# A change to a kernel

A Trainium2 kernel in raw Bass. Each change is traced through the code before it is run; then its result is given, and at the end why.

## The inputs

From the reference program:

~~~python
D_MODEL = 1024
BATCH = 1
SEQ = 256
DEPTH = 2
D_MIX = D_MODEL
S5_WIDTH = D_MIX // 2
S5_GROUP_CH = 16
S5_GROUPS = S5_WIDTH // S5_GROUP_CH
S5_STATE = 64
S5_CHUNK = 128
GLA_WIDTH = D_MIX - S5_WIDTH
GLA_HEADS = 4
GLA_DK = GLA_WIDTH // 2
GLA_HEAD_K = GLA_DK // GLA_HEADS
GLA_HEAD_V = GLA_WIDTH // GLA_HEADS
GLA_GATE_RANK = 16
GLA_GATE_TAU = 16.0
GLA_CHUNK = 64
IN_SPLITS = (S5_WIDTH, S5_WIDTH + GLA_DK, S5_WIDTH + 2 * GLA_DK, S5_WIDTH + 2 * GLA_DK + GLA_WIDTH, S5_WIDTH + 2 * GLA_DK + 2 * GLA_WIDTH)
IN_COLS = S5_WIDTH + 2 * GLA_DK + 2 * GLA_WIDTH + GLA_GATE_RANK
D_FF = 7 * D_MODEL // 2
N_EXPERTS = 8
TOP_K = 2
N_DENSE = (DEPTH + 1) // 2
N_MOE = DEPTH // 2
DN_ALPHA = (2.0 * DEPTH) ** 0.25
DN_BETA = (8.0 * DEPTH) ** -0.25
N_MOD = 6
MOD_STD = 0.1
LN_EPS = 1e-5
RMS_EPS = 1e-6
CHUNK = 64
Q_BLOCK = 128
N_MEM = 256
EPS = 1e-6
DA_HEADS = 4
DA_DIM = 64
DA_VDIM = 2 * DA_DIM
SB_HEADS = 4
SB_DIM = 64
MLA_HEADS = 4
MLA_NOPE = 64
MLA_ROPE = 32
MLA_V = 64
def setup_inputs(seed=0):
    out = dict(first_inputs(seed))
    for name, value in second_inputs(seed + 1).items():
        if name != "x":
            out[name + "_2"] = value
    return out
def setup_inputs(seed=0):
    import zlib
    import numpy as np
    out = dict(_drawn_inputs(seed))
    spreads = {}
    factors = {'mod_b': 2.893,
     's5_lam_re': 64.0,
     's5_lam_im': 40.216,
     's5_log_dt': 4.942,
     's5_b_re': 25.698,
     's5_b_im': 45.076,
     's5_c_re': 8.0,
     's5_c_im': 20.488,
     's5_b_glu': 8.0,
     'gla_b_alpha': 8.0,
     'gla_head_gain': 4.893,
     'moe_b_router': 3.514,
     'mix_norm_g_2': 3.693,
     'da_q_norm_g_2': 8.0,
     'da_k_norm_g_2': 8.0,
     'da_lambda_2': 2.681,
     'da_subln_g_2': 8.0,
     'sb_out_g_2': 8.0,
     'mla_cq_norm_g_2': 8.0,
     'mla_ckv_norm_g_2': 6.389,
     'mla_q_norm_g_2': 8.0,
     'mla_k_norm_g_2': 8.0,
     'mla_out_g_2': 8.0,
     'memx_norm_g_2': 8.0,
     'mem_norm_g_2': 8.0,
     'mem_q_norm_g_2': 8.0,
     'mem_k_norm_g_2': 8.0,
     'ffn_norm_g_2': 3.627}
    for name, (base, spread) in spreads.items():
        noise = np.random.default_rng([zlib.crc32(name.encode()), seed]).standard_normal(out[name].shape)
        drawn = base * np.exp(spread * noise) if base else spread * noise
        out[name] = jnp.asarray(drawn.astype(out[name].dtype))
    for name, factor in factors.items():
        out[name] = (out[name] * factor).astype(out[name].dtype)
    return out
~~~

## The kernel

This version passes the check below. Parts that the changes do not touch are left out, as marked.

~~~python
import math
import numpy as np
import concourse.bass as bass
from concourse import mybir
from contextlib import ExitStack
F32 = mybir.dt.float32
F32R = mybir.dt.float32r
ALU = mybir.AluOpType
ACT = mybir.ActivationFunctionType
AX = mybir.AxisListType
ADD, SUB, MUL, MAX, MIN = ALU.add, ALU.subtract, ALU.mult, ALU.max, ALU.min
D, F, L = 1024, 3584, 2
NE = 8
ALPHA = (2.0 * L) ** 0.25
INC1, INC2 = 2064, 2720
NLEV = 6
RING, SLOT = 5, 2048
NCV, CV = 4, 1024
AR_N = 14848
MAGIC = 12582912.0
C1 = 6.28125
C2 = 2.0 * math.pi - 6.28125
PI_IN = 3.1415925
NEG = -1.0e30
K_ID, K_J, K_MASK = 0, 128, 256
K_IOTA = K_MASK + 7 * 128
K_OH = K_IOTA + 256
K_ROPE = K_OH + 384
K_GM = K_ROPE + 64
K_SB = K_GM + 2
K_ONE = K_SB + 128
K_UP = K_ONE + 128
K_N = K_UP + 128
def t5_buckets(rel):
    nb, exact = 16, 8
    n = np.abs(rel)
    big = exact + (np.log(np.maximum(n, 1).astype(np.float32) / np.float32(exact))
                   / np.float32(math.log(128 / exact)) * np.float32(nb - exact)).astype(np.int32)
    return (rel > 0).astype(np.int32) * nb + np.where(n < exact, n, np.minimum(big, nb - 1))
# ... lines 40 to 64 left out
    def __init__(self, eng, sem, step):
        self.eng, self.sem, self.step, self.val = eng, sem, step, 0
        self.cost, self.kind = (2.9 if step == 16 else 0.2), None
def flat(ws):
    for w in ws:
        if w is None:
            continue
        if isinstance(w, Node):
            yield w
        else:
            yield from flat(w)
class Queues:
    ENG = ("pe", "v", "a", "g", "sp")
    def __init__(self, nc, ctx, name="s_"):
        self.nc, self.ctx, self.name = nc, ctx, name
        self.sem = {e: ctx.enter_context(nc.semaphore(name + e)) for e in self.ENG}
        self.q = {e: [] for e in self.ENG}
        self.last = {e: None for e in self.ENG}
        self.held = {e: [] for e in self.ENG}
        self.nsem = 0
        self.parent = None
    def strand(self):
        s = Queues.__new__(Queues)
        s.nc, s.ctx, s.name, s.sem, s.parent = self.nc, self.ctx, self.name, self.sem, self
        s.q = {e: [] for e in self.ENG}
        s.last = dict(self.last)
        s.held = {e: list(self.held[e]) for e in self.ENG}
        return s
# ... lines 93 to 96 left out
        kind = None
# ... lines 98 to 128 left out
    def new_sem(self):
        if self.parent is not None:
            return self.parent.new_sem()
        self.nsem += 1
        return self.ctx.enter_context(self.nc.semaphore(f"{self.name}d{self.nsem}"))
    def op(self, e, fn, *ws):
        n = Node(e, self.sem[e], 1)
        waits = list(flat(ws)) + self.held[e]
        self.held[e] = []
        if e != "pe" and self.last[e] is not None:
            waits.append(self.last[e])
        self.last[e] = n
        self.q[e].append((fn, waits, n))
        return n
    def place(self, e, *ws):
        n = Node(e, self.sem[e], 1)
        self.q[e].append([None, list(flat(ws)), n])
        self.last[e] = n
        n.entry = self.q[e][-1]
        return n
    @staticmethod
    def fill(n, fn, *ws):
        n.entry[0] = fn
        n.entry[1].extend(flat(ws))
    def dma(self, e, sem, dst, src, *ws, **kw):
        n = Node(e, sem, 16)
        waits = list(flat(ws))
        if e != "sp":
            waits += self.held[e]
            self.held[e] = []
        self.q[e].append((lambda eng: eng.dma_start(dst, src, **kw), waits, n))
        return n
    def fence(self):
        ends = [self.last[e] for e in ("pe", "v", "a", "g") if self.last[e] is not None]
        for e in ("pe", "v", "a", "g"):
            self.held[e] = self.held[e] + ends
        return ends
    def optional(self, sub, flag, flag_node):
        ends = [self.last[e] for e in ("pe", "v", "a", "g") if self.last[e] is not None]
        for e in self.ENG:
            self.q[e].append(((sub, flag, flag_node), ends + [flag_node], Node(e, self.sem[e], 0)))
    def number(self):
        wanted = {id(w) for e in self.ENG for _, ws, _ in self.q[e] for w in ws}
        wanted |= {id(w) for w in self.last.values()}
        total = {}
        for e in self.ENG:
            for fn, _, n in self.q[e]:
                if fn is None:
                    n.val = total.get(id(n.sem), 0)
                elif n.step == 16 or id(n) in wanted:
                    total[id(n.sem)] = total.get(id(n.sem), 0) + n.step
                    n.val = total[id(n.sem)]
    def run(self, e, eng, known=None):
# ... lines 182 to 211 left out
        def _(eng):
            run("pe", eng)
        @block.vector
        def _(eng):
            run("v", eng)
        @block.scalar
        def _(eng):
            run("a", eng)
        @block.gpsimd
        def _(eng):
            run("g", eng)
        @block.sync
        def _(eng):
            run("sp", eng)
def build(nc, w, taps=(), stop=None):
    ctx = ExitStack()
    with ctx:
        main = Queues(nc, ctx)
        over = Queues(nc, ctx, "o_")
        class Q:
            now = main
            new_sem = staticmethod(lambda: Q.now.new_sem())
            op = staticmethod(lambda *a: Q.now.op(*a))
            dma = staticmethod(lambda *a, **k: Q.now.dma(*a, **k))
            fence = staticmethod(lambda: Q.now.fence())
        def sb(name, n):
            return ctx.enter_context(nc.sbuf_tensor(name, [128, n], F32))
        KC = sb("KC", K_N)
        X = sb("X", 2048)[:, :].rearrange("p (t n) -> p t n", t=2)
        H = sb("H", 2048)[:, :].rearrange("p (t n) -> p t n", t=2)
        def sbr(name, n):
            return ctx.enter_context(nc.sbuf_tensor(name, [128, n], F32R))[:, :]
        with nc.sbuf_tensor("HF", [128, 4096], F32) as HF:
            pass
        HTR = sbr("HTR", 4096).rearrange("p (z n) -> p z n", z=2)
        WH, WL = sbr("WH", NCV * CV), sbr("WL", NCV * CV)
        MOD = sb("MOD", 6144)
        ROWS = sb("ROWS", 4608)
        RG = sb("RG", RING * SLOT)
        PC = sb("PC", 128)[:, :].rearrange("p (n c) -> p n c", n=4)
        ST = sb("ST", 512)
        CB = sb("CB", 512)
        BLK = sb("BLK", 256)
        with nc.sbuf_tensor("AR", [128, AR_N], F32) as AR:
            pass
        ATR = sbr("ATR", 2048)
        sb("AR_rest", AR_N - 2048 - 2560)
        DER = sbr("DER", 2048)
        PTR = sbr("PTR", 512)
        PS = ctx.enter_context(nc.psum_tensor("PS", [128, 8, 512], F32))
        scratch = nc.dram_tensor("bias_scratch", (8, 384), F32, kind="Internal").ap()
        HT8 = tuple(HTR[:, z, :].rearrange("p (k n) -> p k n", k=8) for z in range(2))
        IDN = KC[:, K_ID:K_ID + 128]
        JM = KC[:, K_J:K_J + 128]
        def size(o):
            n = 1
            for d in o.shape[1:]:
                n *= d
            return n
        def took(n, cost, kind=None):
            n.cost, n.kind = cost, kind
            return n
        def V(fn, *ws):
            return Q.op("v", fn, *ws)
        def A(fn, *ws):
            return Q.op("a", fn, *ws)
        def G(fn, *ws):
            return Q.op("g", fn, *ws)
        def tt(o, a, b, op, *ws, eng="v"):
            return took(Q.op(eng, lambda e: e.tensor_tensor(o, a, b, op), *ws), 0.07 + size(o) / 960)
        def ts(o, a, s1, s2, op0, op1=None, *ws, eng="v"):
            if s2 is None:
                return took(Q.op(eng, lambda e: e.tensor_scalar(o, a, s1, None, op0), *ws), 0.07 + size(o) / 1900)
            return took(Q.op(eng, lambda e: e.tensor_scalar(o, a, s1, s2, op0, op1), *ws), 0.07 + size(o) / 1900)
        def stt(o, a, s, b, op0, op1, *ws):
            n = V(lambda e: e.scalar_tensor_tensor(out=o, in0=a, scalar=s, in1=b, op0=op0, op1=op1), *ws)
            return took(n, 0.07 + size(o) / 960)
        def red(o, a, op, *ws):
            return took(V(lambda e: e.tensor_reduce(out=o, in_=a, op=op, axis=AX.X), *ws), 0.07 + size(a) / 960)
        def cp(o, a, *ws, eng="v"):
            if eng == "a":
                return took(A(lambda e: e.activation(o, a, ACT.Copy), *ws), 0.1 + size(o) / 1200)
            return took(Q.op(eng, lambda e: e.tensor_copy(o, a), *ws), 0.07 + size(o) / 960)
        def act(o, a, f, *ws, bias=0.0, scale=1.0, acc=None):
            kind = {ACT.Copy: None, ACT.Square: None, ACT.Relu: None, ACT.Abs: None}.get(f, f)
            if acc is None:
                n = A(lambda e: e.activation(o, a, f, bias=bias, scale=scale), *ws)
                return took(n, 0.1 + size(o) / 1200, kind)
            return A(lambda e: e.activation(o, a, f, bias=bias, scale=scale, accum_out=acc), *ws)
        def rcp(o, a, *ws):
            return V(lambda e: e.reciprocal(o, a), *ws)
        def ms(o, val, *ws, eng="v"):
            return Q.op(eng, lambda e: e.memset(o, val), *ws)
        def mm(o, l, r, start, stop_, *ws):
            n = Q.op("pe", lambda e: e.matmul(o, l, r, start=start, stop=stop_), *ws)
            return took(n, 0.214 if size(r) <= 128 or r.dtype == F32R else size(r) / 600)
        def tr(o, a, perm, *ws):
            return Q.op("pe", lambda e: e.transpose(o, a, perm), *ws)
        free = [[] for _ in range(8)]
        def bank(b):
            ws, free[b] = free[b], []
            return PS[:, b, :], ws
        rot = [0]
        mine = [tuple(range(8))]
        def nextbank(banks=None):
            banks = banks or mine[0]
            rot[0] += 1
            b = banks[rot[0] % len(banks)]
            return b, *bank(b)
        ring_sem = [Q.new_sem() for _ in range(RING)]
        ring_use = [None] * RING
        ring_n = [0]
        part_n = [0]
        places = {}
        def reserve(i, pn):
            places[i] = (Q.now.place("a", pn), Q.now.place("v", pn), pn)
        class Part:
            def __init__(self, ring, kk, n, k0, ld, slot, last):
                self.ring, self.kk, self.n, self.k0, self.ld, self.slot, self.last = ring, kk, n, k0, ld, slot, last
            def begin(self):
                self.i = part_n[0]
                part_n[0] += 1
                b, m = self.i % NCV * CV, self.kk * self.n
                hi, lo = WH[:, b:b + m], WL[:, b:b + m]
                na, nv, _ = places.pop(self.i)
                src = self.ring
                Queues.fill(na, lambda e: e.activation(hi, src, ACT.Copy), self.ld)
                Queues.fill(nv, lambda e: e.tensor_tensor(lo, src, hi.bitcast(F32), SUB), na)
                if self.last:
                    ring_use[self.slot] = nv
                self.ready = nv
                self.hi = hi.rearrange("p (k n) -> p k n", k=self.kk)
                self.lo = lo.rearrange("p (k n) -> p k n", k=self.kk)
                return self
            def done(self, pn):
                reserve(self.i + NCV, pn)
        def load_raw(src, kt, n, use):
            kg = min(kt, SLOT // n)
            sv = src.rearrange("(k p) n -> p k n", p=128)
            for g in range(0, kt, kg):
                s = ring_n[0] % RING
                ring_n[0] += 1
                dst = RG[:, s * SLOT:s * SLOT + kg * n].rearrange("p (k n) -> p k n", k=kg)
                nd = Q.dma("sp", ring_sem[s], dst, sv[:, g:g + kg, :], ring_use[s])
                ring_use[s] = pn = use(g, dst, nd)
            return pn
        def hold_back():
            return [(i, places.pop(i)[2]) for i in sorted(places)]
        def resume(back):
            for i, pn in back:
                reserve(i, pn)
        def load(src, kt, n):
# ... lines 364 to 366 left out
            for g in range(0, kt, kg):
                kn = min(kg, kt - g)
                s = ring_n[0] % RING
                ring_n[0] += 1
                dst = RG[:, s * SLOT:s * SLOT + kn * n]
                nd = Q.dma("sp", ring_sem[s], dst.rearrange("p (k n) -> p k n", k=kn), sv[:, g:g + kn, :], ring_use[s])
                kk = min(kn, CV // n)
                for k in range(0, kn, kk):
                    m = min(kk, kn - k)
                    parts.append(Part(dst[:, k * n:(k + m) * n], m, n, g + k, nd, s, k + m >= kn))
            return parts
        def mm3(o, ah, al, bh, bl, start, stop_, *ws):
            mm(o, ah, bh, start, False, *ws)
            mm(o, ah, bl, False, False)
            return mm(o, al, bh, False, stop_)
        def halves(hi, lo, src, *ws):
            n1 = A(lambda e: e.activation(hi, src, ACT.Copy), *ws)
            return [n1, V(lambda e: e.tensor_tensor(lo, src, hi.bitcast(F32), SUB), n1, *ws)]
        def batch(pairs, *ws):
            s = Q.new_sem()
            n = None
            for dst, src in pairs:
                kw = {"allow_slow_non_contiguous": True} if src.ap[-1][0] != 1 else {}
                n = Q.dma("a", s, dst, src, *ws, **kw)
            return n
        out_nodes = []
        tapn = [0]
        def tap(name, ap):
            if name in taps:
                s = Q.new_sem()
                Q.fence()
                nd = Q.dma("a", s, taps[name], ap)
                out_nodes.append(nd)
                for e in ("pe", "v", "a", "g"):
                    Q.now.held[e] = Q.now.held[e] + [nd]
        def rowb(ap, n):
            return ap.partition_broadcast(128)
        cn = batch([(CB[:, 0:8], w["c"].rearrange("o (k p) -> p (o k)", p=128))])
        c0 = batch([(KC[:, :], w["consts"]), (CB[0:96, 128:256], w["mod_b"].rearrange("l (j p) -> (l j) p", p=128)),
                    (X, w["x"].rearrange("o (t p) n -> p (o t) n", p=128))])
        SMALL = sb("SMALL", 640)
        COL = SMALL[:, 0:8]
        ms(COL[:, 0:1], math.pi / 2)
        ms(COL[:, 1:2], 1.0)
        def sm(a, n):
            return SMALL[:, a:a + n]
        def rsqrt_(dst, src, scale, eps, n, *ws):
            m, t = ST[:, 0:n], ST[:, 64:64 + n]
            ts(m, src, scale, eps, MUL, ADD, *ws)
            n1 = act(t, m, ACT.Ln, Q.now.last["v"])
            n2 = act(dst, t, ACT.Exp, scale=-0.5)
            tt(t, dst, dst, MUL, n2)
            tt(t, t, m, MUL)
            ts(t, t, -0.5, 1.5, MUL, ADD)
            return tt(dst, dst, t, MUL)
        def rms(x, o, g, n, dd, gain, scr, st, ws=(), eng2="v", wg=()):
            m = 2 * n
            r = sm(st, m)
            for t in range(2):
                tt(scr[:, t], x[:, t], x[:, t], MUL, *ws)
                red(r[:, t * n:(t + 1) * n], scr[:, t], ADD)
            n3 = rsqrt_(r, r, 1.0 / dd, 1e-6, m)
            for t in range(2):
                rb = r[:, t * n:(t + 1) * n].unsqueeze(2).broadcast_to([128, n, dd])
                tt(o[:, t], x[:, t], rb, MUL)
                last = tt(o[:, t], o[:, t], gain, MUL, *wg)
            return last
        def hview(off, k):
            return tuple(HTR[:, z, off * 256:(off + k) * 256].rearrange("p (k n) -> p k n", k=k) for z in range(2))
        def transposes(src, nb, dst, ready, banks=(4, 5, 6, 7), width=128, perm=IDN, rev=False):
            last = []
            for k0 in range(0, nb, 2):
                kn = min(2, nb - k0)
                b, ps, ws = nextbank(banks)
                for k in range(kn):
                    for t in range(2):
                        c = (1 - t) if rev else t
                        pn = tr(ps[0:width, k * 256 + c * 128:k * 256 + c * 128 + 128],
                                src[:, t, (k0 + k) * width:(k0 + k + 1) * width], perm, ready, ws)
                sv = ps[0:width, 0:kn * 256].rearrange("p (k n) -> p k n", k=kn)
                if isinstance(dst, tuple):
# ... lines 448 to 452 left out
            return last
        def linear(xT, kt, wd, cols, ready, consume, banks=(4, 5, 6, 7)):
            xh, xl = xT
            for n0 in range(0, cols, 512):
# ... lines 457 to 469 left out
        def ffn(xT, ready, wg, wu, wd, nblk):
            xh, xl = xT
            SG = AR[:, 2048:3072].rearrange("p (t n) -> p t n", t=2)
            AC = AR[:, 3072:4096].rearrange("p (t n) -> p t n", t=2)
            AT = [ATR[:, z * 1024:(z + 1) * 1024].rearrange("p (k n) -> p k n", k=4) for z in range(2)]
            at_free, at_ready, ac_free = [None], [None, None], [None, None]
            first_ws = [bank(b)[1] for b in range(4)]
            def up(wx, n, b0):
                bk = [bank(b0), bank(b0 + 2)]
                for p in load(wx[:, n * 512:(n + 1) * 512], 8, 512):
                    p.begin()
                    for t in range(2):
                        tok = slice(t * 128, (t + 1) * 128)
                        for k in range(p.kk):
                            kk = p.k0 + k
                            pn = mm3(bk[t][0], xh[:, kk, tok], xl[:, kk, tok], p.hi[:, k, :], p.lo[:, k, :],
                                     kk == 0, kk == 7, ready, bk[t][1], p.ready)
                    p.done(pn)
                return bk[0][0], bk[1][0], pn
# ... lines 489 to 527 left out
        CW = SMALL[:, 256:272].rearrange("p (e t) -> p e t", t=2)
        RK = SMALL[:, 304:320].rearrange("p (e t) -> p e t", t=2)
        SEL = SMALL[:, 320:336].rearrange("p (t e) -> p t e", t=2)
        FLAG = ctx.enter_context(nc.sbuf_tensor("FLAG", [128, 1], mybir.dt.int32))[:, :]
        ACC = AR[:, 6400:8448].rearrange("p (t n) -> p t n", t=2)
        def moe(part, ready):
            nblk = 7
            SG = AR[:, 2048:3072].rearrange("p (u n) -> p u n", u=2)
            AC = AR[:, 3072:4096].rearrange("p (u n) -> p u n", u=2)
            AT = [ATR[:, z * 1024:(z + 1) * 1024].rearrange("p (u k n) -> p u k n", u=2, k=4) for z in range(2)]
            HE = [HTR[:, z, :].rearrange("p (u k n) -> p u k n", u=2, k=8) for z in range(2)]
            PP = AR[:, 4096:4608].rearrange("p (u t n) -> p u t n", u=2, t=2)
            GM = AR[:, 4608:5632].rearrange("p (g k n) -> p g k n", g=2, k=4)
            PT = PTR.rearrange("p (u n) -> p u n", u=2)
            DE = [DER[:, z * 1024:(z + 1) * 1024] for z in range(2)]
# ... lines 543 to 548 left out
            def choose(e):
                u = e % 2
                for t in range(2):
                    pp_ready[u] = ts(PP[:, u, t], slots, RK[:, e, t:t + 1], None, ALU.is_equal, None, ready, pp_free[u])
# ... lines 553 to 568 left out
            def put_back(e):
                u = e % 2
                ps, ws = bank(2)
                for t in range(2):
                    pn = tr(ps[:, t * 128:(t + 1) * 128], PP[:, u, t], IDN, pp_ready[u], ws)
                pp_free[u] = pn
                nd = cp(PT[:, u], ps[:, 0:256], pn, pt_free[u], eng="a")
                free[2] = [nd]
                pt_ready[u] = nd
            def results(e, pn):
                de_ready[0] = []
                for h in range(2):
                    c = slice(h * 512, (h + 1) * 512)
                    nd = halves(DE[0][:, c], DE[1][:, c], PS[:, h, :], pn, de_free[0])
                    de_ready[0].append(nd)
                    free[h] = nd
# ... lines 585 to 597 left out
            def down(j, e, n):
                bk = [bank(h) if n == 0 else (PS[:, h, :], None) for h in range(2)]
                for p in load(w["moe_w_down"][0, e][n * 512:(n + 1) * 512, :], 4, 1024):
                    p.begin()
                    i = p.k0
                    for h in range(2):
                        c = slice(h * 512, (h + 1) * 512)
                        pn = mm3(bk[h][0], AT[0][:, j % 2, i, :], AT[1][:, j % 2, i, :], p.hi[:, 0, c], p.lo[:, 0, c],
                                 n == 0 and i == 0, n == nblk - 1 and i == 3, at_ready[j % 2], p.ready, bk[h][1])
                    p.done(pn)
                at_free[j % 2] = pn
                return pn
            def up(wx, e, b):
                ps, ws = bank(b)
                for p in load(wx, 8, 512):
                    p.begin()
                    for k in range(p.kk):
                        kk = p.k0 + k
                        pn = mm3(ps, HE[0][:, e % 2, kk, :], HE[1][:, e % 2, kk, :], p.hi[:, k, :], p.lo[:, k, :],
                                 kk == 0, kk == 7, he_ready[e % 2], ws, p.ready)
                    p.done(pn)
                return ps, pn
# ... lines 620 to 624 left out
            for j, (e, n) in enumerate(todo):
# ... lines 626 to 634 left out
                sg_free[u] = an
                if n == 2 and e + 1 < NE:
                    choose(e + 1)
                if n == 3 and e + 1 < NE:
                    gather(e + 1)
                if n == 4 and e + 1 < NE:
                    put_back(e + 1)
                if n == 1 and e:
                    scatter(e - 1)
                if prev is not None:
                    pd = down(j - 1, *prev)
                prev = (e, n)
                ps, ws = bank(4 + 2 * u)
                for i in range(4):
                    pn = tr(ps[:, i * 128:(i + 1) * 128], AC[:, u, i * 128:(i + 1) * 128], IDN, an, ws)
                ac_free[u] = pn
                nd = halves(AT[0][:, u], AT[1][:, u], ps.rearrange("p (k n) -> p k n", k=4), pn, at_free[u])
                free[4 + 2 * u] = nd
                at_ready[u] = nd
                if n == 0 and e:
                    results(e - 1, pd)
            results(NE - 1, down(len(todo) - 1, *prev))
            scatter(NE - 1)
        def post_ln(src_ready, gt, gain, bias, rows_ready, acc=None):
            for t in range(2):
                for h in range(2):
# ... lines 661 to 665 left out
                    stt(X[:, t, c], X[:, t, c], ALPHA, H[:, t, c], MUL, ADD)
            s, ss = sm(8, 2), sm(12, 2)
            n1 = red(s, X, ADD)
            n1 = ts(s, s, -1.0 / D, None, MUL)
# ... lines 670 to 673 left out
            for t in range(2):
                stt(X[:, t], X[:, t], ss[:, t:t + 1], gain, MUL, MUL)
                n1 = tt(X[:, t], X[:, t], bias, ADD)
            return n1
        def reduce_angle(o, a, k):
            ts(k, a, 1.0 / (2.0 * math.pi), MAGIC, MUL, ADD)
            ts(k, k, MAGIC, None, SUB)
            stt(o, k, -C1, a, MUL, ADD)
            stt(o, k, -C2, o, MUL, ADD)
            return ts(o, o, PI_IN, -PI_IN, MIN, MAX)
        def s5_parameters():
            P32 = AR[0:32, 12320:14848]
            def pr(i):
                return P32[:, i * 128:(i + 1) * 128]
            LDT = P32[:, 19 * 128:19 * 128 + 2]
            pl = batch([(pr(0), w["s5_lam_re"].rearrange("l (j g) p -> (l j) (g p)", g=2)),
                        (pr(1), w["s5_lam_im"].rearrange("l (j g) p -> (l j) (g p)", g=2)),
                        (LDT, w["s5_log_dt"].rearrange("l (j g) -> (l j) g", g=2))])
            nd = act(LDT, LDT, ACT.Exp, pl)
            dtb = LDT.unsqueeze(2).broadcast_to([32, 2, 64])
            def v3(a):
                return a.rearrange("p (g q) -> p g q", g=2)
# ... lines 696 to 708 left out
            tt(pr(13), pr(13), pr(7), MUL)
            tt(pr(13), pr(13), pr(12), ADD)
            tt(pr(14), pr(6), pr(10), MUL)
            tt(pr(15), pr(0), pr(0), MUL)
            tt(pr(16), pr(1), pr(1), MUL)
            tt(pr(15), pr(15), pr(16), ADD)
            rcp(pr(15), pr(15))
            tt(pr(16), pr(13), pr(0), MUL)
            tt(pr(17), pr(14), pr(1), MUL)
            tt(pr(16), pr(16), pr(17), ADD)
            tt(pr(16), pr(16), pr(15), MUL)
            tt(pr(17), pr(14), pr(0), MUL)
            tt(pr(18), pr(13), pr(1), MUL)
            tt(pr(17), pr(17), pr(18), SUB)
            n1 = tt(pr(17), pr(17), pr(15), MUL)
            b, ps, ws = nextbank()
            for i, row in enumerate((8, 6, 16, 17)):
                pn = tr(ps[:, i * 32:(i + 1) * 32], pr(row), KC[0:32, K_ID:K_ID + 32], n1, ws)
            nd = cp(PC, ps[:, 0:128].rearrange("p (n c) -> p n c", n=4), pn)
            free[b] = [nd]
        ccol = CB[:, 0:8]
        n1 = ts(sm(16, 8), ccol, -80.0, None, MAX, None, cn)
        n1 = act(sm(16, 8), sm(16, 8), ACT.Exp, n1, scale=-1.0)
        ts(sm(16, 8), sm(16, 8), 1.0, None, ADD, None, n1)
        rcp(sm(16, 8), sm(16, 8))
        cn = tt(sm(24, 8), ccol, sm(16, 8), MUL)
        for e in ("pe", "v", "a", "g"):
            Q.now.held[e] = Q.now.held[e] + [c0]
        MC, MB = sm(400, 96), sm(496, 96)
        bk_, ps, ws = nextbank()
        pn = tr(ps[:, 0:96], CB[0:96, 128:256], KC[0:96, K_ID:K_ID + 96], ws)
        nd = cp(MB, ps[:, 0:96], pn)
        free[bk_] = [nd]
        def modulation(l, n0, n1, bk):
            ps, ws = bank(bk)
            for n in range(n0, n1):
                def use(g, wv, nd, n=n):
                    for j in range(4):
                        c = 4 * n + j
                        for k in range(wv.shape[1]):
                            pn = mm(ps[:, c:c + 1], wv[:, k, j * 128:(j + 1) * 128], sm(24 + g + k, 1),
                                    c == 4 * n0 and g + k == 0, c == 4 * n1 - 1 and g + k == 7, ws, nd, cn)
                    return pn
                pn = load_raw(w["mod_w"][l, :, n * 512:(n + 1) * 512], 8, 512, use)
            a, b = 48 * l + 4 * n0, 48 * l + 4 * n1
            nd = tt(MC[:, a:b], ps[:, 4 * n0:4 * n1], MB[:, a:b], ADD, pn)
            free[bk] = [nd]
            for i in (1, 2, 4, 5):
                if n0 <= 2 * i < n1:
                    c = 48 * l + 8 * i
                    nd = ts(MC[:, c:c + 8], MC[:, c:c + 8], 1.0, None, ADD)
            return nd
        dg_free = [None, None]
        def gate_row(l, i, dst, bk, ready):
            pn = dg_free
            for h in range(2):
                ps, ws = bank(bk)
                for k in range(4):
                    dg = ROWS[:, 3584 + 128 * (k % 2):3712 + 128 * (k % 2)]
                    nd = ts(dg, IDN, MC[:, 48 * l + 8 * i + 4 * h + k:48 * l + 8 * i + 4 * h + k + 1], None, MUL, None,
                            pn[k % 2], ready)
                    pn[k % 2] = mm(ps[:, k * 128:(k + 1) * 128], KC[:, K_ONE:K_ONE + 128], dg, True, True, nd, ws)
                nd = cp(dst[:, h * 512:(h + 1) * 512], ps, list(pn), eng="a")
                free[bk] = [nd]
            return nd
        def modulated(l, isc, ready, dst=HT8):
            out = []
            tmp_free = [None, None]
            for k0 in range(0, 8, 2):
                b, ps, ws = nextbank((4, 5, 6, 7))
                for k in range(2):
                    for t in range(2):
                        pn = tr(ps[:, k * 256 + t * 128:k * 256 + t * 128 + 128],
                                X[:, t, (k0 + k) * 128:(k0 + k + 1) * 128], IDN, ready, ws)
                u = (k0 // 2) % 2
                tmp = H[:, u, 0:512]
                for k in range(2):
                    c = 48 * l + 8 * isc + k0 + k
                    n1 = ts(tmp[:, k * 256:(k + 1) * 256], ps[:, k * 256:(k + 1) * 256], MC[:, c:c + 1],
                            MC[:, c - 8:c - 7], MUL, ADD, pn, tmp_free[u])
                free[b] = [n1]
                t3 = tmp.rearrange("p (k n) -> p k n", k=2)
                nd = halves(dst[0][:, k0:k0 + 2, :], dst[1][:, k0:k0 + 2, :], t3, n1)
                tmp_free[u] = nd
                out.append(nd)
            return out
        first = modulation(0, 0, 4, 3)
        for i in range(NCV):
            reserve(i, None)
        O_D, O_BG, O_HG, O_LMG, O_LMB = 0, 512, 1024, 1536, 2560
        for l in range(L):
            Q.fence()
            pairs = [(ROWS[:, O_D:O_D + 512], rowb(w["s5_d"][l, :], 512)),
                     (ROWS[:, O_BG:O_BG + 512], rowb(w["s5_b_glu"][l, :], 512)),
                     (ROWS[:, O_HG:O_HG + 512], rowb(w["gla_head_gain"][l, :], 512)),
                     (ROWS[:, O_LMG:O_LMG + 1024], rowb(w["ln_mix_g"][l, :], 1024)),
                     (ROWS[:, O_LMB:O_LMB + 1024], rowb(w["ln_mix_b"][l, :], 1024)),
                     (SMALL[:, 40:42], w["gla_b_alpha"][l, :].rearrange("(c p) -> p c", p=128)),
                     (ST[0:16, 128:384], w["gla_w_alpha_up"][l, :, :])]
            rows = batch(pairs)
            GTM, GTF = MOD[:, 0:1024], MOD[:, 1024:2048]
            htn = modulated(l, 1, first)
            PR = AR[:, 0:4128].rearrange("p (t n) -> p t n", t=2)
            flip = [0]
            def to_pr(t, n0, nb, ps, pn):
                flip[0] ^= 1
                return cp(PR[:, t, n0:n0 + nb], ps, pn, eng="a" if flip[0] else "v")
            linear(HT8, 8, w["w_in"][l], INC1, htn, to_pr)
            prn = [Q.now.last["a"], Q.now.last["v"]]
            tap(f"pr{l}", PR)
            Q.fence()
            back = hold_back()
            strands = [main.strand()]
            Q.now = strands[0]
            ready = modulation(l, 4, 12, 3)
            gate_row(l, 2, GTM, 3, ready)
            gate_row(l, 5, GTF, 3, ready)
            if l == 0:
                first = modulation(1, 0, 4, 3)
            strands.append(main.strand())
            Q.now = strands[1]
            mine[0] = (0, 1, 2)
            base = [4128]
            def ar(n):
                a = base[0]
                base[0] += n
                assert base[0] <= AR_N
                return AR[:, a:a + n]
            def pt(n=2):
                return ar(n * 256).rearrange("p (c n) -> p c n", c=n)
            QE = ar(NLEV * 256).rearrange("p (l n) -> p l n", l=NLEV)
            KE = ar(NLEV * 256).rearrange("p (l n) -> p l n", l=NLEV)
            qT, kT, bT, tA, tB = pt(), pt(), pt(), pt(), pt()
            QB = ar(1024).rearrange("p (o c n) -> p o c n", o=2, c=2)
            KD = ar(512).rearrange("p (t n) -> p t n", t=2)
            SMX = MOD[:, 5120:6016]
            SR = ar(256).rearrange("p (o n) -> p o n", o=2)
            STT = ar(768).rearrange("p (s c n) -> p s c n", s=3, c=2)
            ALT = ST[0:16, 384:512]
            b, ps, ws = nextbank()
            for t in range(2):
                pn = tr(ps[0:16, t * 128:(t + 1) * 128], PR[:, t, 2048:2064], IDN, prn, ws)
            nd = cp(tB[0:16, 0, :], ps[0:16, 0:256], pn)
            free[b] = [nd]
            b, ps, ws = nextbank()
            for c in range(2):
                pn = mm(ps[:, c * 256:(c + 1) * 256], ST[0:16, 128 + c * 128:256 + c * 128], tB[0:16, 0, :],
                        True, True, nd, ws, rows)
            for c in range(2):
                nd = ts(tA[:, c, :], ps[:, c * 256:(c + 1) * 256], SMALL[:, 40 + c:41 + c], None, ADD, None, pn)
            free[b] = [nd]
            n1 = act(tB, tA, ACT.Abs, nd)
            n1 = act(tB, tB, ACT.Exp, scale=-1.0)
            n1 = act(tB, tB, ACT.Ln, bias=1.0)
            n1 = ts(tA, tA, 0.0, None, MIN, None, n1)
            n1 = tt(tA, tA, tB, SUB, Q.now.last["a"])
# ... lines 865 to 871 left out
            for c in range(2):
                for t in range(2):
                    pn = tr(ps[:, c * 256 + t * 128:c * 256 + t * 128 + 128],
                            PR[:, t, 512 + c * 128:640 + c * 128], IDN, prn, ws)
            nq = act(qT, ps.rearrange("p (c n) -> p c n", c=2), ACT.Copy, pn, scale=0.125)
            free[b] = [nq]
            b, ps, ws = nextbank()
            for c in range(2):
                for t in range(2):
                    pn = tr(ps[:, c * 256 + t * 128:c * 256 + t * 128 + 128],
                            PR[:, t, 768 + c * 128:896 + c * 128], IDN, prn, ws)
            nk = cp(kT, ps.rearrange("p (c n) -> p c n", c=2), pn, eng="v")
            free[b] = [nk]
            tap(f"bT{l}", bT)
# ... lines 886 to 888 left out
                def odd(a, o=o):
                    return a.rearrange("p c (m h s) -> p (c m) h s", h=2, s=64)[:, :, o, :]
# ... lines 891 to 895 left out
            n1 = act(tA, tA, ACT.Exp, n1)
            n1 = act(sm(48, 8), bT.rearrange("p c (m s) -> p (c m) s", s=64)[:, :, 63], ACT.Exp)
            n1 = tt(tA, kT, tA, MUL, n1)
            b, ps, ws = nextbank()
            for t in range(2):
                for c in range(2):
                    pn = tr(ps[:, t * 256 + c * 128:t * 256 + c * 128 + 128], tA[:, c, t * 128:(t + 1) * 128], IDN, n1, ws)
            nkd = cp(KD, ps.rearrange("p (t n) -> p t n", t=2), pn, eng="v")
            free[b] = [nkd]
            for ch in range(3):
                r0 = (ch % 2) * 64
                for c in range(2):
                    b, ps, ws = nextbank()
                    pn = mm(ps[:, 0:256], KD[r0:r0 + 64, ch // 2, c * 128:(c + 1) * 128],
                            PR[r0:r0 + 64, ch // 2, 1024 + c * 256:1280 + c * 256], True, True, nkd, ws)
                    for hh in range(2):
                        p0 = hh * 64
                        src = ps[p0:p0 + 64, hh * 128:(hh + 1) * 128]
                        if ch == 0:
                            nd = cp(STT[p0:p0 + 64, 0, c, :], src, pn)
                        else:
                            nd = stt(STT[p0:p0 + 64, ch, c, :], STT[p0:p0 + 64, ch - 1, c, :],
# ... lines 918 to 922 left out
            for c in range(2):
                for lev in range(NLEV):
                    s = 32 >> lev
                    def blk(a):
                        return a.rearrange("p (m h s) -> p m h s", h=2, s=s)
# ... lines 928 to 933 left out
                    n3 = tt(KE[:, lev], kT[:, c], tB[:, lev % 2], MUL)
                po, wo_ = bank(0)
                for t in range(2):
                    tok = slice(t * 128, (t + 1) * 128)
                    for hh in range(2):
                        h, p0 = 2 * c + hh, hh * 64
                        b1, b2 = 1, 2
                        p1, w1 = bank(b1)
                        p2, w2 = bank(b2)
                        for lev in range(7):
                            pp, off = (p1, lev * 128) if lev < 4 else (p2, (lev - 4) * 128)
                            kk = KE[p0:p0 + 64, lev, tok] if lev < 6 else kT[p0:p0 + 64, c, tok]
                            qq = QE[p0:p0 + 64, lev, tok] if lev < 6 else qT[p0:p0 + 64, c, tok]
                            pn = mm(pp[:, off:off + 128], kk, qq, True, True, n3, w1, w2, nk, nq)
                        pe_read = pn
                        n4 = tt(SMX[:, 0:512], p1, KC[:, K_MASK:K_MASK + 512], MUL, pn)
                        n5 = tt(SMX[:, 512:896], p2[:, 0:384], KC[:, K_MASK + 512:K_MASK + 896], MUL)
                        free[b1], free[b2] = [n4], [n5]
                        n6 = red(SR[:, hh], SMX.rearrange("p (l i) -> p i l", l=7), ADD, sr_free[hh])
                        oo = po[:, t * 256 + hh * 128:t * 256 + (hh + 1) * 128]
                        vv = PR[:, t, 1024 + h * 128:1152 + h * 128]
                        pn = mm(oo, SR[:, hh], vv, True, False, n6, wo_)
                        sr_free[hh] = pn
                        for o in range(2):
                            ch = 2 * t + o
                            if ch:
                                pn = mm(oo, QB[p0:p0 + 64, o, c, tok], STT[p0:p0 + 64, ch - 1, c, :], False, o == 1,
                                        nqb, nst)
                nd = cp(H[:, :, 512 + c * 256:768 + c * 256], po.rearrange("p (t n) -> p t n", t=2), pn, eng="a")
                free[0] = [nd]
            H4 = H[:, :, 512:1024].rearrange("p t (h n) -> p t h n", h=4)
# ... lines 965 to 982 left out
            BM = MOD[:, 2048:4096].rearrange("p (z j n) -> p z j n", z=2, j=4)
# ... lines 984 to 987 left out
            BD = AR[:, 13344:14368].rearrange("p (z j g h) -> p z j g h", z=2, j=16, g=2)
# ... lines 989 to 994 left out
            def cc(i):
                return PC[:, i, l * 16:(l + 1) * 16].unsqueeze(2).broadcast_to([128, 16, 16])
# ... lines 997 to 1006 left out
            BT_ = BM[:, :, :, 0:128]
            CT_ = BM[:, :, :, 128:256]
# ... lines 1009 to 1028 left out
            def quad(a, i):
                return a[:, i * 1024:(i + 1) * 1024].rearrange("p (j n) -> p j n", j=4)
            CO, SI, T1, T2 = (quad(HF[:, :], i) for i in range(4))
            VR, VI = (quad(AR[:, 12320:14368], i) for i in range(2))
# ... lines 1033 to 1035 left out
            def swap(a):
                return a.rearrange("p (i b) n -> p b i n", b=2)
# ... lines 1038 to 1081 left out
            Y = H[:, :, 0:512]
# ... lines 1083 to 1102 left out
            yn = transposes(Y, 4, yT, n1, banks=(6, 7))
            def glu(t, n0, nb, ps, pn):
                n1 = tt(W1[:, t], ps, ROWS[:, O_BG:O_BG + 512], ADD, pn)
                n2 = ts(W1[:, t], W1[:, t], -80.0, None, MAX)
                n2 = act(W1[:, t], W1[:, t], ACT.Exp, n2, scale=-1.0)
                ts(W1[:, t], W1[:, t], 1.0, None, ADD, None, n2)
                rcp(W1[:, t], W1[:, t])
                tt(Y[:, t], Y[:, t], W1[:, t], MUL)
                return n1
# ... lines 1112 to 1115 left out
            Q.fence()
            def matmul_out(ready, wd, kt, src=HT8):
                for h in range(2):
                    bk = [bank(2 * t + h) for t in range(2)]
# ... lines 1120 to 1138 left out
            else:
                RW = AR[:, 8448:8512].rearrange("p (k e) -> p k e", k=8)
                RWR = [ATR[:, z * 64:(z + 1) * 64].rearrange("p (k e) -> p k e", k=8) for z in range(2)]
                RB = AR[:, 8512:8520]
# ... lines 1143 to 1152 left out
                    def r8(i):
                        return AR[:, 8528 + i * 8:8536 + i * 8]
# ... lines 1155 to 1175 left out
                UP, ONE = KC[:, K_UP:K_UP + 128], KC[:, K_ONE:K_ONE + 128]
# ... lines 1177 to 1223 left out
        R_MIX, R_MX, R_FF = 0, 1024, 2048
        R_DQ, R_DK, R_LP, R_SUB, R_SBO, R_CQ, R_CKV = 3072, 3136, 3200, 3456, 3584, 3648, 3904
        R_MQ, R_MK, R_MO, R_EQ, R_EK = 4032, 4128, 4224, 4288, 4352
        TB = MOD[:, 0:2048].rearrange("p (h n) -> p h n", h=8)
        KMT = MOD[:, 2048:2560].rearrange("p (c n) -> p c n", c=2)
        VM = MOD[:, 2560:3072].rearrange("p (t n) -> p t n", t=2)
        MEMG = MOD[:, 3072:4096]
        def gains(ap, n, d):
            return ap.unsqueeze(1).broadcast_to([128, n, d])
        if stop is None:
# ... lines 1234 to 1241 left out
        for l in range(L if stop is None else 0):
# ... lines 1243 to 1262 left out
            def view(a, n):
                return a.rearrange("p t (n d) -> p t n d", n=n)
            SCR = AR[:, 12800:14848].rearrange("p (t n) -> p t n", t=2)
            PR = AR[:, 0:5440].rearrange("p (t n) -> p t n", t=2)
            rms(view(H, 1), view(H, 1), None, 1, 1024, MEMG.unsqueeze(1), view(SCR, 1), 64, ws=(rows,))
            mt = transposes(H, 8, HT8, Q.now.last["v"])
            def to_kv(t, n0, nb, ps, pn):
                cp(PR[:, t, 0:256], ps[:, 0:256], pn)
                return cp(VM[:, t, :], ps[:, 256:512])
# ... lines 1272 to 1278 left out
            flip = [0]
            def to_pr(t, n0, nb, ps, pn):
                flip[0] ^= 1
                return cp(PR[:, t, n0:n0 + nb], ps, pn, eng="a" if flip[0] else "v")
# ... lines 1283 to 1286 left out
            def ar(n):
                a = base[0]
                base[0] += n
                assert base[0] <= 12800
                return AR[:, a:a + n]
            ET = ar(2048).rearrange("p (m n) -> p m n", m=8)
            AM = ar(1024).rearrange("p (m n) -> p m n", m=4)
            AT2 = ar(1024).rearrange("p (u n) -> p u n", u=4)
            rest = base[0]
            ORDER = (0, 2, 1, 3)
            def by_head(a):
                return a.rearrange("p (a b n) -> p b a n", a=2, b=2)
            def scores(t, maps, wdt, qf, kf, bias, per, bk):
                outs = []
                for i, m in enumerate(maps):
                    if i % per == 0:
                        b = bk[i // per]
                        ps, ws = bank(b)
                    o = ps[:, (i % per) * wdt:(i % per + 1) * wdt]
                    pn = mm(o, qf(m, t), kf(m, wdt), True, not bias, ws)
                    if bias:
                        pn = mm(o, JM, TB[:, m, 128 - 128 * t:128 - 128 * t + wdt], False, True)
                    outs.append((b, o))
                return outs, pn
            def softmax_rows(t, outs, pn, wdt, mask, st, per):
# ... lines 1312 to 1327 left out
                return su, n2
            def pv(t, a_of, n, kb, v_of, dv, po, ready, wo_, vready=None):
                for i in range(n):
                    b, ps, ws = nextbank((4, 5))
# ... lines 1332 to 1363 left out
            def head64(T):
                return lambda m, sl: T[(m % 2) * 64:(m % 2) * 64 + 64, m // 2, sl]
# ... lines 1366 to 1388 left out
            VRV = ar(512).rearrange("p (t n) -> p t n", t=2)
            Z, LG = ET[:, 0:4], ET[:, 4:8]
            CS = ar(1024).rearrange("p (m n) -> p m n", m=4)
# ... lines 1392 to 1439 left out
            KQ = AR[:, 0:1536].rearrange("p (z t n) -> p z t n", z=2, t=2)
            VV = AR[:, 1536:2048].rearrange("p (t n) -> p t n", t=2)
            cqT, ckT = hview(0, 2), hview(2, 1)
            KR = ar(64).rearrange("p (t n) -> p t n", t=2)
# ... lines 1444 to 1451 left out
            qv, kv_ = view(KQ[:, 0], 4), view(KQ[:, 1], 4)
            def to_q(t, n0, nb, ps, pn):
                return cp(KQ[:, 0, t, :], ps, pn)
            def to_k(t, n0, nb, ps, pn):
                p4 = ps.rearrange("p (h n) -> p h n", h=4)
                cp(kv_[:, t, :, 0:64], p4[:, :, 0:64], pn)
                cp(kv_[:, t, :, 64:96], KR[:, t, :].unsqueeze(1).broadcast_to([128, 4, 32]))
                return cp(VV[:, t, :].rearrange("p (h n) -> p h n", h=4), p4[:, :, 64:128])
# ... lines 1460 to 1469 left out
                    def s4(i):
                        return SCR[:, 0, i * 64:(i + 1) * 64].rearrange("p (h n) -> p h n", h=4)
# ... lines 1472 to 1481 left out
            def attend(qf, kf, wdt_of, v_of, hcol, mask):
                for t in range(2):
                    wdt = wdt_of(t)
                    outs, pn = scores(t, ORDER, wdt, qf, kf, False, 2, (0, 1))
                    su, en = softmax_rows(t, outs, pn, wdt, mask, 64, 2)
                    bo, po, wo_ = nextbank((6, 7))
                    pn = pv(t, lambda i: ET[:, i], 4, wdt // 128, v_of, 64, po, en, wo_)
                    nd = tt(by_head(H[:, t, hcol:hcol + 256]), po[:, 0:256].rearrange("p (b a n) -> p b a n", a=2, b=2),
                            su.rearrange("p (b a) -> p b a", a=2).unsqueeze(3).broadcast_to([128, 2, 2, 64]), MUL, pn)
                    free[bo] = [nd]
                    Q.fence()
# ... lines 1493 to 1499 left out
            def add_to_x(pn):
                for t in range(2):
                    for h in range(2):
                        c = slice(h * 512, (h + 1) * 512)
                        nd = tt(X[:, t, c], X[:, t, c], PS[:, 2 * t + h, :], ADD, pn)
                        free[2 * t + h] = [nd]
                return nd
# ... lines 1507 to 1509 left out
            Q.fence()
            def to_mq(t, n0, nb, ps, pn):
                return cp(PR[:, t, 0:256], ps, pn)
            linear(HT8, 8, g_("w_mem_q"), 256, htn, to_mq)
# ... lines 1514 to 1543 left out
_INS = ['x', 'c', 'mod_w', 'mod_b', 'w_in', 'w_out', 's5_lam_re', 's5_lam_im', 's5_log_dt', 's5_b_re', 's5_b_im',
# ... lines 1545 to 1551 left out
def kernel(**inputs):
# ... lines 1553 to 1558 left out
    for name, a in host.items():
        arrays[f"in_{name}"] = a
        args[name] = nc.dram_tensor(f"in_{name}", a.shape, mybir.dt.from_np(a.dtype), kind="ExternalInput").ap()
    args["out"] = nc.dram_tensor("out_0", (1, 256, D), F32, kind="ExternalOutput").ap()
# ... lines 1563 to 1566 left out
~~~

## The check

Each version is built for the chip and then run in the instruction-level simulator with its race detector on. The run must end, and the outputs must be finite and agree with the reference within bounds. A version can fail by a data race, a semaphore race, a deadlock, NaN or inf, wrong values, a read of memory that it has not written, or a refusal by the build. The simulator fills memory that was never written with NaN and refuses most reads of bytes that still belong to an earlier tile.

## Change 1, to the kernel above

~~~diff
--- before.py
+++ after.py
@@ -259,6 +259,7 @@
         DER = sbr("DER", 2048)
         PTR = sbr("PTR", 512)
         PS = ctx.enter_context(nc.psum_tensor("PS", [128, 8, 512], F32))
+        mrow = nc.dram_tensor("mod_rows", (2, 6144), F32, kind="Internal").ap()
         scratch = nc.dram_tensor("bias_scratch", (8, 384), F32, kind="Internal").ap()
         HT8 = tuple(HTR[:, z, :].rearrange("p (k n) -> p k n", k=8) for z in range(2))
         IDN = KC[:, K_ID:K_ID + 128]
@@ -304,7 +305,7 @@
             return Q.op(eng, lambda e: e.memset(o, val), *ws)
         def mm(o, l, r, start, stop_, *ws):
             n = Q.op("pe", lambda e: e.matmul(o, l, r, start=start, stop=stop_), *ws)
-            return took(n, 0.214 if size(r) <= 128 or r.dtype == F32R else size(r) / 600)
+            return took(n, 0.214 if size(r) <= 128 or r.dtype == F32R else size(r) / 590)
         def tr(o, a, perm, *ws):
             return Q.op("pe", lambda e: e.transpose(o, a, perm), *ws)
         free = [[] for _ in range(8)]
@@ -739,38 +740,42 @@
         pn = tr(ps[:, 0:96], CB[0:96, 128:256], KC[0:96, K_ID:K_ID + 96], ws)
         nd = cp(MB, ps[:, 0:96], pn)
         free[bk_] = [nd]
+        row_free, row_sem = [None] * 4, [Q.new_sem() for _ in range(4)]
         def modulation(l, n0, n1, bk):
-            ps, ws = bank(bk)
             for n in range(n0, n1):
-                def use(g, wv, nd, n=n):
-                    for j in range(4):
-                        c = 4 * n + j
-                        for k in range(wv.shape[1]):
-                            pn = mm(ps[:, c:c + 1], wv[:, k, j * 128:(j + 1) * 128], sm(24 + g + k, 1),
-                                    c == 4 * n0 and g + k == 0, c == 4 * n1 - 1 and g + k == 7, ws, nd, cn)
+                ps, ws = bank(bk)
+                def use(g, wv, nd):
+                    for k in range(wv.shape[1]):
+                        pn = mm(ps[0:1, :], sm(24 + g + k, 1), wv[:, k, :], g + k == 0, g + k == 7, ws, nd, cn)
                     return pn
                 pn = load_raw(w["mod_w"][l, :, n * 512:(n + 1) * 512], 8, 512, use)
+                row = MOD[0:1, (n % 4) * 512:(n % 4 + 1) * 512]
+                nd = cp(row, ps[0:1, :], pn, row_free[n % 4], eng="a")
+                free[bk] = [nd]
+                row_free[n % 4] = Q.dma("a", row_sem[n % 4], mrow[l:l + 1, n * 512:(n + 1) * 512], row, nd)
+            return list(row_free)
+        def mod_columns(l, n0, n1, bk, sent):
             a, b = 48 * l + 4 * n0, 48 * l + 4 * n1
-            nd = tt(MC[:, a:b], ps[:, 4 * n0:4 * n1], MB[:, a:b], ADD, pn)
+            m = b - a
+            nd = batch([(ST[0:m, 384:512], mrow[l, n0 * 512:n1 * 512].rearrange("(j p) -> j p", p=128))],
+                       sent, mc_free[0])
+            ps, ws = bank(bk)
+            mc_free[0] = pn = tr(ps[:, 0:m], ST[0:m, 384:512], KC[0:m, K_ID:K_ID + m], nd, ws)
+            nd = tt(MC[:, a:b], ps[:, 0:m], MB[:, a:b], ADD, pn)
             free[bk] = [nd]
-            for i in (1, 2, 4, 5):
+            for i in (1, 4):
                 if n0 <= 2 * i < n1:
                     c = 48 * l + 8 * i
                     nd = ts(MC[:, c:c + 8], MC[:, c:c + 8], 1.0, None, ADD)
             return nd
-        dg_free = [None, None]
-        def gate_row(l, i, dst, bk, ready):
-            pn = dg_free
-            for h in range(2):
-                ps, ws = bank(bk)
-                for k in range(4):
-                    dg = ROWS[:, 3584 + 128 * (k % 2):3712 + 128 * (k % 2)]
-                    nd = ts(dg, IDN, MC[:, 48 * l + 8 * i + 4 * h + k:48 * l + 8 * i + 4 * h + k + 1], None, MUL, None,
-                            pn[k % 2], ready)
-                    pn[k % 2] = mm(ps[:, k * 128:(k + 1) * 128], KC[:, K_ONE:K_ONE + 128], dg, True, True, nd, ws)
-                nd = cp(dst[:, h * 512:(h + 1) * 512], ps, list(pn), eng="a")
-                free[bk] = [nd]
-            return nd
+        mc_free, gate_free = [None], [None]
+        def gate_row(l, i, dst, sent):
+            bias = ROWS[:, 3584:4608]
+            rd = batch([(dst, rowb(mrow[l, i * 1024:(i + 1) * 1024], 1024)),
+                        (bias, rowb(w["mod_b"][l, i * 1024:(i + 1) * 1024], 1024))], sent, gate_free[0])
+            tt(dst, dst, bias, ADD, rd)
+            gate_free[0] = ts(dst, dst, 1.0, None, ADD)
+            return gate_free[0]
         def modulated(l, isc, ready, dst=HT8):
             out = []
             tmp_free = [None, None]
@@ -792,7 +797,7 @@
                 tmp_free[u] = nd
                 out.append(nd)
             return out
-        first = modulation(0, 0, 4, 3)
+        first = mod_columns(0, 0, 4, 3, modulation(0, 0, 4, 3))
         for i in range(NCV):
             reserve(i, None)
         O_D, O_BG, O_HG, O_LMG, O_LMB = 0, 512, 1024, 1536, 2560
@@ -820,11 +825,12 @@
             back = hold_back()
             strands = [main.strand()]
             Q.now = strands[0]
-            ready = modulation(l, 4, 12, 3)
-            gate_row(l, 2, GTM, 3, ready)
-            gate_row(l, 5, GTF, 3, ready)
+            sent = modulation(l, 4, 12, 3)
+            mod_columns(l, 6, 10, 3, sent)
             if l == 0:
-                first = modulation(1, 0, 4, 3)
+                first = mod_columns(1, 0, 4, 3, modulation(1, 0, 4, 3))
+            gate_row(l, 2, GTM, [sent, row_free])
+            gate_row(l, 5, GTF, None)
             strands.append(main.strand())
             Q.now = strands[1]
             mine[0] = (0, 1, 2)
~~~

### Trace

1. The hunks, in order.
 - `mrow`: a new Internal DRAM tensor (2, 6144).
 - `mm`: its cost divisor goes from 600 to 590, an estimate only.
 - `modulation`: per `n`, one `[1,512]` product in `ps[0:1, :]` of bank 3, copied to `MOD[0:1, (n % 4) * 512:...]` and sent to `mrow` on four `row_sem`.
 - `mod_columns`: a DMA of `mrow` into `ST[0:m, 384:512]`, a transpose into bank 3, and an add into `MC`. The +1 loop shrinks to `(1, 4)`.
 - `gate_row`: two broadcast DMAs, into GTM or GTF and into `ROWS[:, 3584:4608]`, then two Vector operations.
 - Callers: `first`, the body of strand 0, and the order of the gate rows.

2. Shapes of the matmul. `mm(ps[0:1, :], sm(24 + g + k, 1), wv[:, k, :], ...)` has stationary [128,1], moving [128,512] and output [1,512] fp32. That is 2 KiB, exactly one bank, which is the limit the Trainium skill's PSUM page gives. `load_raw` has `kg = min(8, 2048 // 512) = 4`, so `g` is 0 then 4. Start holds at g+k = 0 and stop at 7. Each `n` is its own group, and no other group is open in bank 3 between them. All 512 columns of partition 0 are written before the copy reads them.

3. Bank 3 turnover. For each `n`, `ps, ws = bank(bk)` takes the previous copy's node out of `free[3]`. The matmuls wait on it, the copy waits on `pn`, and `free[bk] = [nd]` is set. `mod_columns` takes the last copy node the same way and leaves its Vector add behind. Strand 1 rotates over `(0, 1, 2)`, so bank 3 stays with strand 0 as far as the printed lines show. PE writing against a ScalarE or VectorE read is thus ordered.

4. Staging rows. First call, n = 0..3: slots 0..3, `row_free` all None, each DMA brings its semaphore to 16. Layer 0, n = 4: the copy into slot 0 waits `row_free[0]` (16), and its DMA makes 32. At n = 8 the copy waits 32 and the DMA makes 48. n = 11 does the same in slot 3. `modulation(1, 0, 4, 3)` waits 48 and makes 64. In layer 1, n = 4 waits 64. Can two DMAs share a semaphore in flight? The next one waits on the copy that waited for the full count of the previous one, so only one is ever outstanding.

5. Does `sent` go stale when `row_free` is later changed? `return list(row_free)` copies it. In layer 0, `sent` holds 48 on each, which covers n = 8..11 directly. The DMAs of n = 4..7 were completed before the copies of n = 8..11, by their waits. So `mrow[0, 2048:6144]` has landed when `sent` holds. The plain list `row_free` passed to `gate_row` is flattened inside `dma` at once.

6. Columns. `mod_columns(l, 6, 10, 3, sent)` reads `mrow[l, 3072:5120]`, m = 40 - 24 = 16, and writes `MC[:, 48l+24:48l+40]`. `modulated` with `isc` reads columns `8*isc` and `8*isc - 8`: isc = 1 needs 0..15 (call 0,4) and isc = 4 would need 24..39 (call 6,10). The +1 falls on i = 1 for n0 = 0 (0 <= 2 < 4) and i = 4 for n0 = 6 (6 <= 8 < 10). The call site of the second `modulated` is in left-out lines, but the old loop gave +1 to chunks 1, 2, 4 and 5, which agrees with scales 1 and 4 and gates 2 and 5. The gates now receive +1 in `ts(dst, dst, 1.0, None, ADD)`.

7. Transpose operands. `ST[0:16, 384:512]` is [16,128], the identity is `KC[0:16, K_ID:K_ID+16]`, and the output is `ps[:, 0:16]`. The DMA fills all sixteen rows of 128. `tr` waits that DMA, and the next call's DMA waits `mc_free[0]`, the earlier transpose. `mc_free` is bound after the function is defined but before its first call.

8. Is `ST[:, 384:512]` used by another strand at that time? `ALT = ST[0:16, 384:512]` names exactly these bytes in strand 1. The printed gate code writes the transposed rows to `tB[0:16, 0, :]` and multiplies from there; `ALT` has no printed use, and 128 columns could not hold the 256 tokens. The alpha matrix is in 128:384 and `rsqrt_` uses 0:n and 64:64+n. Lines 865 to 871 and much of the S5 strand are left out, so a use there cannot be excluded.

9. Gate rows over the staging. GTM is `MOD[:, 0:1024]` and GTF is `MOD[:, 1024:2048]`, so partition 0 of both overlaps the slots. Does a broadcast DMA overwrite a row still being sent? The first gate batch carries `[sent, row_free]`, after `modulation(1, ...)` in layer 0, so all four outgoing DMAs have completed. Moving the gate rows after that call is what makes this hold: in the earlier position the next layer's staging would have destroyed GTM.

10. The second `gate_row(l, 5, GTF, None)` names no `sent`. Its DMAs sit on the ScalarE queue behind the first batch, whose issue already waited for `sent` and `row_free`; they also wait `gate_free[0]`, a Vector node after `rd`. `rd` is the second DMA on a fresh semaphore, value 32, so both transfers of a batch have landed before `tt`. The wait on `gate_free[0]` also protects `bias` from being overwritten while read. Both reads of `mrow` are ordered by completion counts, as the Trainium skill's DMA page requires.

11. Layer 1: do its staging copies or gate DMAs destroy layer 0's GTM or GTF too early? Strand 0 inherits `held` from `Q.fence()`, so its first ScalarE copy waits for the ends of all engines, and the later ScalarE DMAs follow it in the queue. Layer 0's `modulation(1, 0, 4, 3)` ran before layer 0's own gate rows were written.

12. `bias` grows from 256 to 1024 columns of `ROWS`, 3584:4608, inside the 4608 allocated. The row loads of this half end at `O_LMB + 1024 = 3584`. No printed line of the other strands touches 3840:4608; the left-out S5 lines cannot be checked. The consumers of GTM and GTF come after the join and read behind the final Vector `ts`.

13. Deadlock: ScalarE stops on `gate_free[0]`, whose Vector operations need `rd`, issued earlier on the same ScalarE queue, and the Vector operations before them. The staging copies need DMAs issued earlier on that queue too. Every wait points backwards in creation order, and `hold_back()` removes the unfilled places before the strands; `weave` itself is left out. Four row semaphores and eight batch semaphores are added, small against the 256 on the core, of which some are reserved.

14. Weighing: every printed hazard closes. The riskiest new access is the broadcast DMA into GTM over the staging rows, closed by `gate_row(l, 2, GTM, [sent, row_free])`. The residual doubt is a hidden user of `ST[:, 384:512]` or `ROWS[:, 3840:4608]` in a parallel strand, which would be a data race. The forecast is a pass.

Verdict before the run: it passes the check (chance of passing: 80 in 100).

### Result

The version passed the check.

## Why change 1 passed

A near version failed with a semaphore race:

~~~text
SemaphoreRace: Activation (I-27971) waits for semaphore $120 s_d11 >= 16, which can be met by Activation (I-27919) (incremented it to 16) and also by Activation (I-27965) (incremented it to 64): on hardware the wait may pass after either.
~~~

From that version to this one:

~~~diff
--- before.py
+++ after.py
@@ -741,7 +741,6 @@
         nd = cp(MB, ps[:, 0:96], pn)
         free[bk_] = [nd]
-        row_free = [None] * 4
+        row_free, row_sem = [None] * 4, [Q.new_sem() for _ in range(4)]
         def modulation(l, n0, n1, bk):
-            sent = Q.new_sem()
             for n in range(n0, n1):
                 ps, ws = bank(bk)
@@ -754,6 +753,6 @@
                 nd = cp(row, ps[0:1, :], pn, row_free[n % 4], eng="a")
                 free[bk] = [nd]
-                out = row_free[n % 4] = Q.dma("a", sent, mrow[l:l + 1, n * 512:(n + 1) * 512], row, nd)
-            return out
+                row_free[n % 4] = Q.dma("a", row_sem[n % 4], mrow[l:l + 1, n * 512:(n + 1) * 512], row, nd)
+            return list(row_free)
         def mod_columns(l, n0, n1, bk, sent):
             a, b = 48 * l + 4 * n0, 48 * l + 4 * n1
@@ -831,5 +830,5 @@
             if l == 0:
                 first = mod_columns(1, 0, 4, 3, modulation(1, 0, 4, 3))
-            gate_row(l, 2, GTM, [sent, *row_free])
+            gate_row(l, 2, GTM, [sent, row_free])
             gate_row(l, 5, GTF, None)
             strands.append(main.strand())
~~~

The easiest place to break is the staging loop in `modulation`, where four `mrow` DMAs can be outstanding while a later copy reuses a slot. The line that keeps it right is `Q.dma("a", row_sem[n % 4], ...)`, with `nd = cp(row, ps[0:1, :], pn, row_free[n % 4], eng="a")`. Each slot has its own semaphore, and its next DMA follows a copy that awaited the previous full count, 16, then 32, 48, 64 and, at n = 8 of layer 1, 80. So one increment can meet each such wait.

The near version gave all DMAs of one call a single `sent`. For n = 4 to 7 they bring it to 16, 32, 48 and 64. The copy for n = 8 waits `row_free[0]`, that is >= 16, with the other three possibly unfinished. The message fits: a wait for 16 on `s_d11`, met by the increment to 16 and by that to 64. That n = 4 and n = 7 issued them, and n = 8 waited, is likely, since the message names no source lines.

The rule comes from the message: an increment that a wait for a DMA did not count must be ordered after that wait or after the increments that it counted, and the increment to 64 was ordered after neither. The DMA skill page supports it: one semaphore per in-flight slot, because a later DMA's early engine completions can fill the count. The chip behaviour of either version is not run.

The trace in hindsight. The forecast was right. Step 4 decided it: it asked whether two DMAs can share a semaphore in flight and closed that with the wait on the same slot's previous full count on that slot's own semaphore. The near version had the same wait on `row_free[n % 4]`, but on a semaphore that the other slots' DMAs raised too. Recounted, its 16, 32, 48 and 64 hold, as do 16 columns in step 6, 32 in step 10 and eight batch semaphores in step 13. Steps 8 and 12 left open a hidden user of `ST[:, 384:512]` or `ROWS[:, 3840:4608]`; the run shows no race there in the simulator. Steps 6 and 13 also leaned on left-out lines, the second `modulated` call and `weave`.

To carry over. When a change sends rows by DMA from rotating staging slots, check that a wait for one slot's count cannot be met by another slot's DMA that is ordered neither after the wait nor after the DMAs that it counted. One semaphore per slot, with reuse waiting for that slot's full count, ensures this.
